# A change to a kernel

A Trainium2 kernel in raw Bass. Each change is traced through the code before it is run; then its result is given, and at the end why.

## The inputs

From the reference program:

~~~python
D_MODEL = 1024
BATCH = 1
SEQ = 256
DEPTH = 2
CHUNK = 64
Q_BLOCK = 128
A_HEADS = 8
A_HEAD_DIM = 64
A_WIDTH = A_HEADS * A_HEAD_DIM
IDX_HEADS = 8
IDX_DIM = 64
TOPK_MAX = 256
B_WIDTH = 512
B_GROUPS = 8
SHORT_CONV = 3
C_WIDTH = 512
POOL_WINDOWS = (2, 4, 8, 16)
C_GROUPS = len(POOL_WINDOWS)
C_GROUP_DIM = C_WIDTH // C_GROUPS
D_HEADS = 8
D_NOPE = 64
D_ROPE = 32
D_V = 64
Q_LORA = 384
KV_LORA = 256
ROPE_BASE = 10000.0
D_FF = 2816
FFN_CONV = 3
LN_EPS = 1e-5
RMS_EPS = 1e-6
DN_ALPHA = (2 * DEPTH) ** 0.25
DN_BETA = (8 * DEPTH) ** -0.25
NEG = -1e30
EVEN_SIZES = (A_WIDTH, A_WIDTH, A_WIDTH, IDX_HEADS * IDX_DIM, IDX_DIM, IDX_HEADS,
              B_WIDTH, B_WIDTH, B_WIDTH)
EVEN_IN = sum(EVEN_SIZES)
EVEN_OUT = A_WIDTH + B_WIDTH
ODD_SIZES = (C_WIDTH, Q_LORA, KV_LORA, D_ROPE)
ODD_IN = sum(ODD_SIZES)
ODD_OUT = C_WIDTH + D_HEADS * D_V
N_EVEN = (DEPTH + 1) // 2
N_ODD = DEPTH // 2
DEPTH_2 = 1
HEAD_DIM = 64
N_HEADS_SB = 8
N_HEADS_FOX = 8
N_HEADS_MOBA = 8
def setup_inputs(seed=0):
    out = dict(first_inputs(seed))
    for name, value in second_inputs(seed + 1).items():
        if name != "x":
            out[name + "_2"] = value
    return out
def setup_inputs(seed=0):
    import zlib
    import numpy as np
    out = dict(_drawn_inputs(seed))
    spreads = {}
    factors = {'ada_b': 3.943,
     'ln_mix_g': 3.239,
     'ln_mix_b': 2.726,
     'ln_ffn_g': 3.396,
     'ln_ffn_b': 3.044,
     'q_norm_g': 8.0,
     'w_uq': 3.067,
     'kv_norm_g': 8.0,
     'norm_mix_2': 4.403,
     'norm_mlp_2': 9.459,
     'norm_final_2': 7.376}
    for name, (base, spread) in spreads.items():
        noise = np.random.default_rng([zlib.crc32(name.encode()), seed]).standard_normal(out[name].shape)
        drawn = base * np.exp(spread * noise) if base else spread * noise
        out[name] = __import__('jax').numpy.asarray(drawn.astype(out[name].dtype))
    for name, factor in factors.items():
        out[name] = (out[name] * factor).astype(out[name].dtype)
    return out
~~~

## The kernel

This version passes the check below. Parts that the changes do not touch are left out, as marked.

~~~python
from contextlib import ExitStack
import numpy as np
import concourse.bass as bass
from concourse import mybir
ALU = mybir.AluOpType
ACT = mybir.ActivationFunctionType
AX = mybir.AxisListType
F32 = mybir.dt.float32
F32R = mybir.dt.float32r
P = 128
S = 256
TT = S // P
D = 1024
KD = D // P
# ... lines 15 to 18 left out
D_FF = 2816
NB_FF = D_FF // P
# ... lines 21 to 38 left out
UC = 256
CHUNKW = KD * UC
AC = 512
MOD_BLOCKS = 6 * D // AC
CONST_AT = {}
def shape_constants():
# ... lines 45 to 55 left out
        inside = (back >= 0) & (back < w)
        bands.append(inside / w - np.eye(P))
        bands.append(inside[:, 0:PAD] / np.minimum(s[:, 0:PAD] + 1, w) - np.eye(P)[:, 0:PAD])
        bands.append(((P + back)[:, 0:PAD] < w) / w)
    parts = {
        "ident": np.eye(P),
        "ones": np.ones((P, P)),
        "suffix": (t >= s).astype(np.float32),
        "past_T": np.concatenate([np.where(t < s, 0.0, NEG), zero, np.where(t < s, 0.0, NEG)], 1),
        "causal": np.concatenate([zero, causal], 1),
        "chunk": np.concatenate([zero, chunk], 1),
        "dist_chunk": np.concatenate([t - s + P, np.abs(t - s) - BIG * (chunk < 0) * -1.0], 1),
        "dist_causal": np.concatenate([t - s + P, np.where(s <= t, t - s, BIG)], 1),
        "rope": cs,
        "bands": np.concatenate(bands, 1),
    }
    at = 0
    cols = []
    for name, a in parts.items():
        CONST_AT[name] = (at, at + a.shape[1])
        at += a.shape[1]
        cols.append(a.astype(np.float32))
    return np.ascontiguousarray(np.concatenate(cols, 1))
N_CONST = shape_constants().shape[1]
N_BAND = P + 2 * PAD
N_KEPT = N_CONST - len(WINDOWS) * N_BAND
DSA, MLA, FOX, MOBA = range(4)
ATT_SET = {DSA: 0, MLA: 0, FOX: 0, MOBA: 1}
def build(nc, W, consts, out):
    units = []
    def unit(name, src, c0, n, nkt):
        units.append(dict(name=name, width=nkt * n, n=n, nkt=nkt, src=src, c0=c0, kind="cols"))
        return len(units) - 1
    def slot(g):
        return CHUNKW // 2 * (g // 2 % 2) if units[g]["width"] <= CHUNKW // 2 and units[g]["name"] != "ffn2" else 0
    def before(g):
        a, w = slot(g), units[g]["width"]
        p = g - 2
        while p >= 0 and not (slot(p) < a + w and a < slot(p) + units[p]["width"]):
# ... lines 95 to 101 stand in the diff
    G_QKV = {DSA: [unit("qkv", ev_in, UC * j, UC, KD) for j in range(6)]}
    G_CX = []
    for b in range(4):
        G_CX.append(len(units))
        units.append(dict(name="cx", width=CHUNKW, src=ev_in, c0=(2632 + P * b, 3144 + P * b), kind="pair"))
    G_BG = [unit("bg", ev_in, 2120 + UC * j, UC, KD) for j in range(2)]
    G_EO = [unit("ev_out", W["ev_w_out"][0], UC * j, UC, KD) for j in range(4)]
    def ffn_units(f, w_up, nb, half):
        g0 = len(units)
        for b in range(nb):
            if half:
                units.append(dict(name="ffn", width=CHUNKW, src=w_up, c0=(P * b, half + P * b), kind="pair"))
            else:
                units.append(dict(name="ffn2", width=KD * P, n=P, nkt=KD, src=w_up, c0=P * b, kind="cols"))
        return g0
    FFN_G0 = [ffn_units(0, W["ffn_w_up"][0], NB_FF, D_FF)]
    G_Z = [unit("z", od_in, 512, 256, KD), unit("z", od_in, 768, 256, KD), unit("z", od_in, 1024, 160, KD)]
    G_U = [unit("u", od_in, UC * j, UC, KD) for j in range(2)]
    uq = W["w_uq"][0].rearrange("k (h c) -> k h c", h=HEADS)
    ukv = W["w_ukv"][0].rearrange("k (h c) -> k h c", h=HEADS)
    def head_unit(name, src, h0, nh, c0, nc_, nkt):
        units.append(dict(name=name, width=nkt * nh * nc_, n=nh * nc_, nh=nh, hc=nc_, h0=h0, c0=c0, nkt=nkt,
                          src=src, kind="heads"))
        return len(units) - 1
    G_QR = head_unit("qr", uq, 0, 8, 64, 32, 3)
    G_QN, G_KN = [], []
    for j in range(2):
        G_QN.append(head_unit("qn", uq, 4 * j, 4, 0, 64, 3))
        G_KN.append(head_unit("kn", ukv, 4 * j, 4, 0, 64, 2))
    G_VV = [head_unit("vv", ukv, 4 * j, 4, 64, 64, 2) for j in range(2)]
    G_OO = [unit("od_out", W["od_w_out"][0], UC * j, UC, KD) for j in range(4)]
    FFN_G0.append(ffn_units(1, W["ffn_w_up"][1], NB_FF, D_FF))
    G_F = unit("f", w2in, 3072, P, KD)
    G_QKV[FOX] = [unit("qkv", w2in, 1536 + UC * j, UC, KD) for j in range(6)]
    G_QKV[MOBA] = [unit("qkv", w2in, 3080 + UC * j, UC, KD) for j in range(6)]
    G_QKVS = [unit("qkv", w2in, UC * j, UC, KD) for j in range(6)]
    G_GATE = [unit("gate", w2in, 4616 + UC * j, UC, KD) for j in range(12)]
    G_LIFT = {}
    BRANCHES = (1, 2, 0)
# ... lines 141 to 143 left out
    G_WO = [unit("out2", W["w_out_2"][0], UC * j, UC, KD) for j in range(4)]
    FFN_G0.append(ffn_units(2, W["w_up_2"][0], NB_FF2, 0))
    NU = len(units)
    FFN_NB = [NB_FF, NB_FF, NB_FF2]
    FFN_D0 = [0, NB_FF, 2 * NB_FF]
# ... lines 149 to 155 left out
    def att_turns(a):
        for h in range(HEADS):
            turn(("score", a, h), h % 4)
            turn(("tr", a, h), h % 4)
            if h % 2 == 0:
                turn(("pv", a, h // 2), 6 if a == DSA else 6 + h // 2 % 2)
# ... lines 162 to 174 left out
    att_turns(DSA)
# ... lines 176 to 180 left out
    ffn_turns(0)
    turn(("modc", 1, 0), 6)
    ht_turns(2)
    for half in range(2):
        turn(("modr", 1, 0, half), half)
    turn("latT0", 0)
    turn("latT1", 1)
    turn("latT2", 6)
    turn("krT", 7)
    for i in range(2):
        turn(f"band{i}", 6 + i)
    for i in range(2):
        turn(f"mix{i}", 6 + i)
    turn("qrT", 3)
    att_turns(MLA)
    turn(("modc", 1, 1), 7)
    turn(("last", 1), 3)
    ht_turns(3)
    ffn_turns(1)
    ht_turns(4)
    turn("ccol", 6)
    att_turns(FOX)
    att_turns(MOBA)
    for st in range(HEADS + 2):
        if st < HEADS:
            turn(("z", st), st % 2)
        if 1 <= st <= HEADS:
            turn(("sfx", st - 1), 2 + (st - 1) % 2)
        if st >= 2 and st % 2 == 0:
            turn(("pv", "stick", st // 2 - 1), 6 + (st // 2 - 1) % 2)
    turn(("last", 2), 3)
    ht_turns(5)
    ffn_turns(2)
    ctx = ExitStack()
    with ctx:
        def sb(name, shape, dt=F32):
            return ctx.enter_context(nc.sbuf_tensor(name, shape, dt))
        def sem(name):
            return ctx.enter_context(nc.semaphore(name))
# ... lines 220 to 226 stand in the diff
        hh = sb("h_hi", [P, KD, S], F32R)
        hl = sb("h_lo", [P, KD, S], F32R)
        hf = sb("h_full", [P, KD, S])
        yh = sb("y_hi", [P, KD, S], F32R)
        yl = sb("y_lo", [P, KD, S], F32R)
        att = sb("att", [P, 2, 3072])
        ada1 = sb("ada1", [P, CHUNKW])
        cst = sb("consts", [P, N_KEPT])
        work = sb("work", [P, 3072])
        grow = sb("gate_rows", [P, 2, D])
        cols = sb("cols", [P, 512])
        small = sb("small", [P, 256])
        def C(name):
            return cst[:, CONST_AT[name][0]:CONST_AT[name][1]]
        ident, ones = C("ident"), C("ones")
        ada = [att[:, 1, 0:CHUNKW], ada1[:, :], att[:, 0, 0:CHUNKW], accg[:, 4 * D:4 * D + CHUNKW]]
        kiT = att[:, 1, 2304:2560]
        hff = hf[:, :, :].rearrange("p k t -> p (k t)")
        qiT = hf[:, 0:4, :]
        ybc = hf[:, 0:4, :]
        def qT(a):
            return att[:, a, 0:1024].rearrange("p (b t) -> p b t", b=4)
        def kT(a):
            return att[:, a, 1024:2048].rearrange("p (b t) -> p b t", b=4)
        def vv(a):
            return att[:, a, 2048:3072].rearrange("p (t n) -> p t n", t=TT)
        lnrow = att[:, 0, 0:2 * D].rearrange("p (a n) -> p a n", a=2)
        xn = att[:, 1, 0:TT * D].rearrange("p (t n) -> p t n", t=TT)
        mixed = att[:, 1, 0:2 * S].rearrange("p (k t) -> p k t", k=2)
        stage = [work[:, P * i:P * (i + 1)] for i in range(4)]
        stage_c = work[0:KD, 512:512 + P]
        PCOLS = 101
        ev_conv = cols[:, 0:12]
        pool_scale = cols[:, 12:16]
        q_gain = cols[:, 16:19]
        kv_gain = cols[:, 19:21]
        mix_gain = cols[:, 21:29]
        mlp_gain = cols[:, 29:37]
        modT = cols[:, 37:37 + 64].rearrange("p (l j) -> p l j", l=2)
# ... lines 266 to 286 left out
        wi = small[:, 64:80]
        top8 = small[:, 80:88]
        bnst = small[:, 168:216].rearrange("p (t a) -> p t a", t=2)
        mv = small[:, 112:116].rearrange("p (t a) -> p t a", t=2)
        var = small[:, 116:120]
        rstd = small[:, 120:124]
        ssq = small[:, 124:126]
        half_neg = small[:, 216:220]
        ccol = small[:, 128:144].rearrange("p (t h) -> p t h", t=2)
        bfor = small[0:8, 144:145]
        table_scratch = small[:, 152:153]
        fold = small[:, 220:228]
        sqs = small[:, 164:168]
        zrow = accg[:, 0:1344].rearrange("p (t n) -> p t n", t=TT)
        urow = accg[:, 1344:2368].rearrange("p (t n) -> p t n", t=TT)
        bandm = accg[:, 2368:2368 + 4 * N_BAND].rearrange("p (g n) -> p g n", g=4)
        pooled = accg[:, 3008:4032].rearrange("p (g n) -> p g n", g=4)
        qrow = work[:, 1536:2048].rearrange("p (t n) -> p t n", t=TT)
        rt = [work[:, 2048:2176], work[:, 2176:2304]]
        qrot = work[:, 2304:2816].rearrange("p (t n) -> p t n", t=TT)
        krot = work[:, 2816:3072].rearrange("p (t n) -> p t n", t=TT)
        pool_w = ada1[:, 0:512].rearrange("p (g n) -> p g n", g=4)
        qrT = att[:, 1, 0:512].rearrange("p (b t) -> p b t", b=2)
        krT = att[:, 1, 512:768]
        sq_scr = att[:, 1, 768:768 + Q_LORA]
        latn = att[:, 1, 1152:1152 + 1280].rearrange("p (t n) -> p t n", t=TT)
        downf = down[:, :, :, :].rearrange("p a b n -> p (a b n)")
        lat_h = downf[:, 0:1280].rearrange("p (k t) -> p k t", k=5)
        lat_l = downf[:, 1280:2560].rearrange("p (k t) -> p k t", k=5)
        gates = accg[:, :].rearrange("p (k t) -> p k t", k=24)
        o_h = [yh[:, 0:4, :], yh[:, 4:8, :], downf[:, 0:1024].rearrange("p (k t) -> p k t", k=4)]
        o_l = [yl[:, 0:4, :], yl[:, 4:8, :], downf[:, 1024:2048].rearrange("p (k t) -> p k t", k=4)]
        f_t = [hf[0:8, i, :] for i in range(4)]
        spare_h, spare_l = (a[:, 4:8, :].rearrange("p k t -> p (k t)") for a in (yh, yl))
        act_spare = yh[:, 2, :], yl[:, 2, :]
        SPARE = [sum((NB_FF, NB_FF)[:f + 1]) - 1 for f in range(2)]
        def down_home(d):
            if d in SPARE:
                return spare_h, spare_l
            return down[:, d % 2, 0, :], down[:, d % 2, 1, :]
# ... lines 327 to 333 stand in the diff
        hi_up, lo_up, hi_dn, lo_dn = sem("hi_up"), sem("lo_up"), sem("hi_dn"), sem("lo_dn")
        down_done = sem("down_done")
        c_in, stage_in, const_in, x_in, ln_in, pw_in, out_done = (sem(n) for n in (
            "c_in", "stage_in", "const_in", "x_in", "ln_in", "pool_w_in", "out_done"))
        grow_in = [sem(f"gate_rows_in{i}") for i in range(2)]
        dve_chain, act_chain, pool_chain = sem("dve_chain"), sem("act_chain"), sem("pool_chain")
        cond_exp, ada_acc = sem("cond_exp"), sem("ada_acc")
        mod_done, mod_row, gate_rows = sem("mod_done"), sem("mod_row"), sem("gate_rows")
        gate_sum, gate_copied = sem("gate_sum"), sem("gate_copied")
        row_ready, h_hi, x_scaled, x_ready = (sem(n) for n in ("row_ready", "h_hi", "x_scaled", "x_ready"))
        h_lo_pool, h_lo_dve = sem("h_lo_pool"), sem("h_lo_dve")
        var_ready, rstd_ready = sem("var_ready"), sem("rstd_ready")
        idx_relu, wi_rows, bg_ready = sem("idx_relu"), sem("wi_rows"), sem("bg_ready")
        max_ready, exp_done, pv_done, o_hi = (sem(n) for n in ("max_ready", "exp_done", "pv_done", "o_hi"))
        cg_ready, yb_hi = sem("cg_ready"), sem("yb_hi")
        tap_done, gate_done, silu_done, prod_done, act_hi, act_lo = (sem(n) for n in (
            "tap_done", "gate_done", "silu_done", "prod_done", "act_hi", "act_lo"))
        lat_sq, lat_norm, lat_hi = sem("lat_sq"), sem("lat_norm"), sem("lat_hi")
        pool_hi, rot_ready, band_in = (sem(n) for n in ("pool_hi", "rot_ready", "band_in"))
        f_log, c_ready = sem("f_log"), sem("c_ready")
        z_ready, soft_log, w_ready = sem("z_ready"), sem("soft_log"), sem("w_ready")
        final_sq, final_gain, out_ready = sem("final_sq"), sem("final_gain"), sem("out_ready")
        gate_ready, mix_ready, mix_hi = sem("gate_ready"), sem("mix_ready"), sem("mix_hi")
        ATT_N = {DSA: 0, MLA: 1, FOX: 2, MOBA: 3, "stick": 4}
# ... lines 358 to 364 stand in the diff
            b, _, k = turns[name]
            eng.wait_ge(bank_full[b], k)
            return bank[b]
        def evacuated(eng, name):
            b, k, _ = turns[name]
            eng.wait_ge(bank_free[b], k + 1)
        def free(name):
            return bank_free[turns[name][0]]
        def unit_full(eng, g):
            eng.wait_ge(bank_full[4 + g % 2], g // 2 + 1)
            return bank[4 + g % 2]
        def unit_evacuated(eng, g):
            eng.wait_ge(bank_free[4 + g % 2], g // 2 + 1)
        def unit_free(g):
            return bank_free[4 + g % 2]
        class Chain:
            def __init__(self, eng, semaphore):
                self.eng, self.sem, self.base, self.k = eng, semaphore, 0, 0
            def mark(self, ins):
                self.k += 1
                ins.then_inc(self.sem, 1)
                return self.k
            def need(self, k):
                self.eng.wait_ge(self.sem, self.base + k)
            def __call__(self, ins):
                self.need(self.mark(ins))
            def enter(self, i, first, per):
                self.start = self.base + self.k
                self.base, self.k = i * per + (self.start - first * per), 0
            def leave(self, iterations, per):
                assert self.k == per, (self.k, per)
                self.base, self.k = self.start + iterations * per, 0
        POWERS = [("even", 0), ("even", 1), ("ffn", 0, 0), ("ffn", 0, 1), "latent", ("odd", 0), ("odd", 1), ("ffn", 1, 0),
                  ("ffn", 1, 1), ("rms", 0), ("rms", 1), ("out2", 0), ("out2", 1), ("final", 0), ("final", 1)]
        def powered(eng, name):
            eng.wait_ge(rstd_ready, POWERS.index(name) + 1)
        def highs(n, kt):
            return kt // 2 + 1 if n == 0 else 4 + KD * (n - 1) + kt + 1
        LATENT_BANKS = ((0, 2), (2, 4), (4, 5))
# ... lines 404 to 409 left out
        FILL = {DSA: halves(G_CX + G_BG, (3, 1, 2, 1, 2, 1, 1, 1)),
                MLA: [[(g, 1) for g in G_KN[1:] + G_VV], [], [(G_OO[0], (0, 1))], [], [(G_OO[0], (2, 3))], [(G_OO[0], (4,))], [], [(G_OO[0], (5,))]],
                FOX: halves(G_QKV[MOBA], (3, 1, 2, 1, 2, 1, 1, 1)), MOBA: halves(G_QKVS, (3, 1, 2, 1, 2, 1, 1, 1)),
# ... lines 413 to 417 left out
        MOD_PE = (2, 3)
# ... lines 419 to 422 left out
        SUM_ATT = [9, 10, 11, 12]
        SUM_EVEN = [13, 14, 15]
        MOD_FFN = 16
        SUM_AFTER = [MOD_FFN + NB_FF - 1 + i for i in range(3)]
        MOD_FFN1 = MOD_FFN + NB_FF + 2
        def half_at(a):
            a += 2 * len(MOD_PE) if a >= MOD_START else 0
            return a // (2 * MOD_BLOCKS), a // 2 % MOD_BLOCKS, a % 2
        def block_at(layer, j):
            i = (j + 2 * layer) % MOD_BLOCKS if layer or j < MOD_BLOCKS - 2 else j - (MOD_BLOCKS - 2)
            return slice(AC * i, AC * (i + 1))
        def summed(eng, layer, j):
            n = 2 * (MOD_BLOCKS * layer + j + 1)
            eng.wait_ge(ada_acc, n if n <= MOD_START else n - 2 * len(MOD_PE))
        block = ctx.enter_context(nc.Block())
        def rows(a):
            return a.rearrange("a (b n) -> (a b) n", n=P)
        STAGED = [(stage[0][0:12, :], rows(W["ev_conv_w"][0])), (stage[0][12:16, :], rows(W["pool_scale"])),
                  (stage[0][16:19, :], rows(W["q_norm_g"])), (stage[0][19:21, :], rows(W["kv_norm_g"])),
                  (stage[0][21:29, :], rows(W["norm_mix_2"])), (stage[0][29:37, :], rows(W["norm_mlp_2"])),
                  (stage[1], rows(W["ffn_conv_w"][0])[0:P, :]), (stage[2], rows(W["ffn_conv_w"][1])[0:P, :]),
                  (stage[3][0:4, :], rows(W["ffn_conv_w"][0])[P:132, :]),
                  (stage[3][4:8, :], rows(W["ffn_conv_w"][1])[P:132, :]),
                  (bfor, W["b_forget_2"].rearrange("a n -> n a"))]
        for a, name in enumerate(("ln_mix_g", "ln_mix_b", "ln_ffn_g", "ln_ffn_b")):
            STAGED.append((stage[3][8 + 16 * a:24 + 16 * a, :], W[name].rearrange("l (k n) -> (l k) n", n=P)))
        for layer in range(2):
            for part in range(2):
                r0, at = 24 * part, 37 + 32 * layer + 16 * part
                STAGED.append((stage[0][at:at + 16, :], rows(W["ada_b"][layer:layer + 1, P * r0:P * (r0 + 16)])))
        def ada_half(a):
            return half_of(*half_at(a))
        def half_of(layer, j, half):
            return W["ada_w"][layer][AC * half:AC * (half + 1), AC * j:AC * (j + 1)].rearrange("(t p) n -> p t n", p=P)
        def load_gates(eng, layer, w):
            eng.dma_start(grow[:, w, :], W["ada_b"][layer:layer + 1, (3 * w + 2) * D:(3 * w + 3) * D]
                          .partition_broadcast(P)).then_inc(grow_in[layer], 16)
        @block.sync
        def _(sp_):
            def load_unit(g):
# ... lines 463 to 470 stand in the diff
                        src = u["src"][:, u["c0"][a]:u["c0"][a] + P].rearrange("(t p) n -> p t n", p=P)
                        sp_.dma_start(dst[:, :, a, :], src).then_inc(landed, 16)
                elif u["kind"] == "heads":
                    nkt, n = u["nkt"], u["n"]
                    for t in range(nkt):
                        dst = raw[s][:, at + t * n:at + (t + 1) * n].rearrange("p (h c) -> p h c", h=u["nh"])
                        src = u["src"][t * P:(t + 1) * P, u["h0"]:u["h0"] + u["nh"], u["c0"]:u["c0"] + u["hc"]]
# ... lines 478 to 484 stand in the diff
                        sp_.dma_start(dst[:, a:b, :], src[:, a:b, :]).then_inc(landed, 16)
            def load_mod(e):
                if e >= 2:
                    sp_.wait_ge(mod_done, e - 1)
                s = e % 2
                dst, src = ada[2 + s].rearrange("p (t n) -> p t n", t=KD // 2), half_of(0, MOD_PE[e // 2], s)
                if e < 3:
                    sp_.dma_start(dst, src).then_inc(mod_in[s], 16)
                else:
                    for i in range(2):
                        sp_.dma_start(dst[:, 2 * i:2 * i + 2, :], src[:, 2 * i:2 * i + 2, :]).then_inc(mod_in[1 + i], 16)
            def load_ada(a):
                s = a % 2
                if a >= 2:
                    sp_.wait_ge(ada_acc, a - 1)
                sp_.dma_start(ada[s].rearrange("p (t n) -> p t n", t=KD // 2), ada_half(a)).then_inc(ada_in[s], 16)
            for a in range(MOD_START):
                load_ada(a)
                load_mod(a)
                if a == MOD_START - 2:
                    sp_.dma_start(x[:, :, :], W["x"][0].rearrange("(t p) n -> p t n", p=P)).then_inc(x_in, 16)
            for g in range(2):
                load_unit(g)
            for a in SUM_FIRST:
                load_ada(a)
            early = {G_KI: SUM_EARLY[0], G_QKV[DSA][0]: SUM_EARLY[1], G_QKV[DSA][2]: SUM_IDX, G_QKV[DSA][3]: SUM_ATT[0],
                     G_QKV[DSA][4]: SUM_ATT[1]}
            for g in range(G_KI, G_EO[-1] + 1):
                load_unit(g)
                if g in early:
                    load_ada(early[g])
                if g == G_QKV[DSA][1]:
                    i1 = CONST_AT["ones"][1]
                    sp_.dma_start(cst[:, i1:], consts[:, i1:N_KEPT]).then_inc(const_in, 16)
            for k in range(2):
                load_unit(FFN_G0[0] + k)
            def load_up(f, b, i, k):
                g0 = FFN_G0[f]
                s, u = (g0 + k) % 2, units[g0]
                sp_.wait_ge(lo_up, b + (g0 - 1))
                if u["kind"] == "pair":
                    dst = raw[s][:, :].rearrange("p (t a n) -> p t a n", t=KD, a=2)
                    for a in range(2):
                        src = u["src"][:, bass.ds(b * P + a * D_FF, P)].rearrange("(t p) n -> p t n", p=P)
                        sp_.dma_start(dst[:, :, a, :], src).then_inc(raw_in[s], 16)
                else:
                    dst = raw[s][:, 0:KD * P].rearrange("p (t n) -> p t n", t=KD)
                    for a in range(2):
                        src = u["src"][a * 512:(a + 1) * 512, bass.ds(b * P, P)].rearrange("(t p) n -> p t n", p=P)
# ... lines 534 to 539 stand in the diff
            def load_all_ffn(f):
                if f == 0:
                    load_ada(MOD_FFN)
                if f == 1:
                    sp_.wait_ge(pv_done, att_count(MLA, HEADS - 1))
                    load_ada(MOD_FFN1)
                if f > 0:
                    for k in range(2):
                        load_up(f, k, 0, k)
                load_down(f, 0, 0)
                with sp_.Fori(1, FFN_NB[f] // 2) as i:
                    for k in range(2):
                        load_up(f, 2 * i + k, i, k)
                        load_down(f, 2 * i + (k - 1), 1 - k)
                load_down(f, FFN_NB[f] - 1, 1)
            load_all_ffn(0)
            for g in G_Z + G_U[:1]:
                load_unit(g)
            load_ada(SUM_AFTER[2])
            evacuated(sp_, ("modc", 1, 0))
            sp_.dma_start(bandm, consts[:, N_KEPT:].rearrange("p (g n) -> p g n", g=4)).then_inc(band_in, 16)
            for g in G_U[1:]:
                load_unit(g)
            for g in range(G_QR, G_KN[0] + 1):
                load_unit(g)
            sp_.wait_ge(ada_acc, SUM_AFTER[2] + 1)
            sp_.dma_start(pool_w, W["pool_w"][0].rearrange("g c d -> c g d")).then_inc(pw_in, 16)
            for g in range(G_QN[1], G_OO[-1] + 1):
                load_unit(g)
            load_all_ffn(1)
            for g in range(G_F, FFN_G0[2]):
                load_unit(g)
            load_all_ffn(2)
            for tt, c, ready in ((0, slice(0, D), (row_ready, 13)), (1, slice(0, D // 2), (out_ready, 1)),
                                 (1, slice(D // 2, D), (row_ready, 14))):
                sp_.wait_ge(*ready)
                sp_.dma_start(out[0, P * tt:P * (tt + 1), c], xn[:, tt, c]).then_inc(out_done, 16)
            sp_.wait_ge(out_done, 16 * 3)
        raw_loads = [0] * len(raw_in)
        raw_need = []
        for g, u in enumerate(units):
            raw_loads[landing(g)] += 16 * (u["nkt"] if u["kind"] == "heads" else 2)
            raw_need.append(raw_loads[landing(g)])
        @block.gpsimd
        def _(pool):
            def lo_unit(g):
# ... lines 586 to 588 left out
                w = slice(slot(g), slot(g) + units[g]["width"])
                nc.gpsimd.tensor_tensor(ul[g % 2][:, w], raw_home(g)[:, w], uh[g % 2][:, w].bitcast(F32),
                                        ALU.subtract).then_inc(lo_up, 1)
            def lo_down(d):
                pool.wait_ge(hi_dn, d + 1)
                hi, lo = down_home(d)
                nc.gpsimd.tensor_tensor(lo, rawd[d % 2][:, :], hi.bitcast(F32), ALU.subtract).then_inc(lo_dn, 1)
            def power(name, src, dst, eps):
                n, w = POWERS.index(name), dst.shape[1]
                pool.wait_ge(var_ready, n + 1)
                nc.gpsimd.tensor_scalar(dst, src, eps, None, ALU.add).then_inc(pool_chain, 1)
                pool.wait_ge(pool_chain, n + 2)
                nc.gpsimd.tensor_tensor(dst, dst, half_neg[:, 0:w], ALU.pow).then_inc(rstd_ready, 1)
# ... lines 602 to 623 left out
            def ffn(f):
                g0, d0, nb = FFN_G0[f], FFN_D0[f], FFN_NB[f]
                w = units[g0]["width"]
                def body(i, k):
# ... lines 628 to 630 left out
                    nc.gpsimd.tensor_tensor(ul[s][:, 0:w], raw[s][:, 0:w], uh[s][:, 0:w].bitcast(F32),
                                            ALU.subtract).then_inc(lo_up, 1)
                    pool.wait_ge(hi_dn, b + (d0 + 2))
                    nc.gpsimd.tensor_tensor(down[:, 1 - k, 1, :], rawd[1 - k][:, :], down[:, 1 - k, 0, :].bitcast(F32),
                                            ALU.subtract).then_inc(lo_dn, 1)
# ... lines 636 to 641 left out
            for dst, src in STAGED:
                pool.dma_start(dst, src).then_inc(stage_in, 16)
# ... lines 644 to 646 left out
            for g in range(2, G_EO[-1] + 2):
# ... lines 648 to 650 left out
            lo_unit(G_EO[-1] + 2)
            h_low(1)
            lo_down(FFN_D0[0])
# ... lines 654 to 667 left out
            lo_down(FFN_D0[1])
            ffn(1)
            lo_unit(G_F + 1)
            powers(("ffn", 1), spread, LN_EPS)
            powers(("rms",), total, D * RMS_EPS)
            for g in range(G_F + 2, G_WO[-1] + 2):
# ... lines 674 to 676 left out
            lo_unit(G_WO[-1] + 2)
            lo_down(FFN_D0[2])
            ffn(2)
            powers(("final",), total, D * RMS_EPS)
        @block.scalar
        def _(act):
            link = Chain(act, act_chain)
            def hi_unit(g):
                if g >= NU:
                    return
                s, w = g % 2, slice(slot(g), slot(g) + units[g]["width"])
                act.wait_ge(raw_in[landing(g)], raw_need[g])
                if before(g) >= 0:
                    act.wait_ge(bank_full[4 + s], before(g) // 2 + 1)
                nc.scalar.activation(uh[s][:, w], raw_home(g)[:, w], ACT.Copy).then_inc(hi_up, 1)
            def hi_down(d):
# ... lines 693 to 696 left out
                nc.scalar.activation(down_home(d)[0], rawd[s][:, :], ACT.Copy).then_inc(hi_dn, 1)
            def h_high(n, columns, scale, shift):
# ... lines 699 to 717 left out
                for q in range(4):
# ... lines 719 to 721 left out
                    for i in range(2):
                        kt = 2 * q + i
                        dst, src = hh[:, kt, :], o[:, S * i:S * (i + 1)]
                        if shift is None:
                            ins = nc.scalar.activation(dst, src, ACT.Copy, scale=scale[:, kt:kt + 1])
                        else:
                            ins = nc.scalar.activation(dst, src, ACT.Identity, scale=scale[:, kt:kt + 1],
                                                       bias=shift[:, kt:kt + 1])
                        ins.then_inc(h_hi, 1)
            def evac(g, dst, scale=1.0, then=None):
                b = unit_full(act, g)
                nc.scalar.activation(dst, b[:, :].rearrange("p (k t) -> p k t", k=2), ACT.Copy, scale=scale
# ... lines 734 to 758 left out
            def attention(a, filler):
# ... lines 760 to 764 left out
                for p in range(PAIRS):
                    for h in (2 * p, 2 * p + 1):
                        evac_pt(a, h)
                    if p and a == DSA:
                        out_high(a, p - 1)
                    if p == 1 and a == DSA:
# ... lines 771 to 774 left out
                    if p and a != DSA:
# ... lines 776 to 786 left out
            def ffn(f, after_blocks=None):
                g0, d0, nb = FFN_G0[f], FFN_D0[f], FFN_NB[f]
                w = units[g0]["width"]
                half = units[g0]["kind"] == "pair"
                act0 = sum(FFN_NB[:f])
                def body(i, k, fixed):
                    b, s = 2 * i + k, (g0 + k) % 2
                    prod = bank[6][:, S * k:S * (k + 1)]
                    def act_high():
                        dst = act_spare[0] if fixed and d0 + b in SPARE else acth[k]
                        nc.scalar.activation(dst, prod, ACT.Copy).then_inc(act_hi, 1)
# ... lines 798 to 813 left out
                    elif fixed:
                        hi_unit(g0 + b + 2)
                    else:
                        act.wait_ge(raw_in[s], i * 32 + raw_need[g0 + 2 + k])
                        nc.scalar.activation(uh[s][:, 0:w], raw[s][:, 0:w], ACT.Copy).then_inc(hi_up, 1)
# ... lines 819 to 837 left out
                    elif fixed:
                        hi_down(d0 + b + 1)
                    else:
                        act.wait_ge(rawd_in[1 - k], i * 16 + (16 * ((d0 + k + 1) // 2) + 16))
                        act.wait_ge(down_done, b + d0)
                        nc.scalar.activation(down[:, 1 - k, 0, :], rawd[1 - k][:, :], ACT.Copy).then_inc(hi_dn, 1)
# ... lines 844 to 873 left out
            evac_qkv(G_QKV[DSA][0], 0, 0)
            for h in range(HEADS):
                b = full(act, ("idx", h))
                nc.scalar.activation(b[:, 0:384], b[:, 0:384], ACT.Relu).then_inc(idx_relu, 1)
                if h == 3:
                    evac_qkv(G_QKV[DSA][1], 0, 1)
            for j in range(2, 6):
                evac_qkv(G_QKV[DSA][j], 0, j)
# ... lines 882 to 905 left out
            attention(DSA, even_filler)
            load_sum(SUM_EVEN[1])
            for j, g in enumerate(G_EO):
# ... lines 909 to 912 left out
            hi_down(FFN_D0[0])
# ... lines 914 to 922 left out
            at = 0
            for g in G_Z:
                n = units[g]["n"]
                b = unit_full(act, g)
                nc.scalar.activation(zrow[:, :, at:at + n], b[:, 0:2 * n].rearrange("p (t n) -> p t n", t=TT),
# ... lines 928 to 930 left out
                at += n
# ... lines 932 to 997 left out
            hi_down(FFN_D0[1])
# ... lines 999 to 1004 left out
            unit_evacuated(act, G_F)
            hi_unit(G_F + 2)
            evac_qkv(G_QKV[FOX][0], 0, 0)
# ... lines 1008 to 1010 left out
            for j, g in enumerate(G_QKV[FOX][1:]):
                evac_qkv(g, 0, j + 1)
            attention(FOX, lambda g: evac_qkv(g, 1, g - G_QKV[MOBA][0]))
# ... lines 1014 to 1050 left out
            for g in G_WO:
                other(g)
            hi_down(FFN_D0[2])
            h_high(5, "stage", mlp_gain, None)
            ffn(2)
            for j in range(4):
                tt, c = j // 2, slice(512 * (j % 2), 512 * (j % 2 + 1))
                evacuated(act, ("acc", 2, j))
                nc.scalar.activation(hff[:, 512 * j:512 * (j + 1)], x[:, tt, c], ACT.Square, accum_out=sqs[:, j:j + 1]
# ... lines 1060 to 1064 left out
            for tt, c in ((0, slice(0, D)), (1, slice(D // 2, D))):
# ... lines 1066 to 1069 left out
        def _(pe):
# ... lines 1071 to 1086 left out
            def unit_cols(g, mh, ml, blocks=(0, P), ready=None, part=None):
                o = bank[4 + g % 2] if part else unit_begin(g)
                s, n = g % 2, units[g].get("n", UC)
                nkt = units[g].get("nkt", KD)
                for i, c in enumerate(blocks):
                    if part not in (None, i):
                        continue
                    for kt in range(nkt):
                        if ready and i == 0:
                            pe.wait_ge(*ready(kt))
                        a = slice(slot(g) + kt * n + c, slot(g) + kt * n + c + P)
# ... lines 1098 to 1100 left out
                        else:
                            mm = product(o[:, S * i:S * (i + 1)], uh[s][:, a], ul[s][:, a], mh[:, kt, :], ml[:, kt, :],
                                         kt == 0, kt == nkt - 1)
                    if i == 0:
                        pe.wait_ge(lo_up, g + 1)
                        for kt in range(nkt):
                            a = slice(slot(g) + kt * n + c, slot(g) + kt * n + c + P)
                            mm = nc.tensor.matmul(o[:, 0:S], ul[s][:, a], mh[:, kt, :], start=False, stop=kt == nkt - 1)
                if part != 0:
                    mm.then_inc(bank_full[4 + s], 1)
            def unit_rows(g, sth, stl, ready=None, order=None, part=None):
                o = bank[4 + g % 2] if part else unit_begin(g)
                s, n = g % 2, units[g].get("n", UC)
                order = order or range(units[g].get("nkt", KD))
                for tt in range(TT):
                    if part not in (None, tt):
                        continue
                    for i, kt in enumerate(order):
                        if ready and tt == 0:
                            pe.wait_ge(*ready(kt))
                        a, t = slice(slot(g) + kt * n, slot(g) + kt * n + n), slice(P * tt, P * (tt + 1))
# ... lines 1122 to 1127 left out
                    if tt == 0:
                        pe.wait_ge(lo_up, g + 1)
                        for i, kt in enumerate(order):
                            nc.tensor.matmul(c, sth[:, kt, t], ul[s][:, slot(g) + kt * n:slot(g) + kt * n + n],
# ... lines 1132 to 1134 left out
            def last_rows(g, name, sth, stl, ready=None, order=None):
                own, other, s = unit_begin(g), begin(name), g % 2
                order = order or range(KD)
                for tt in range(TT):
                    c, t = (other, own)[tt][:, 0:UC], slice(P * tt, P * (tt + 1))
                    for i, kt in enumerate(order):
                        if ready and tt == 0:
                            pe.wait_ge(*ready(kt))
                        a = slice(slot(g) + kt * UC, slot(g) + (kt + 1) * UC)
                        nc.tensor.matmul(c, sth[:, kt, t], uh[s][:, a], start=i == 0, stop=False)
                        nc.tensor.matmul(c, stl[:, kt, t], uh[s][:, a], start=False, stop=False)
                    if tt == 0:
                        pe.wait_ge(lo_up, g + 1)
                    for i, kt in enumerate(order):
                        a = slice(slot(g) + kt * UC, slot(g) + (kt + 1) * UC)
# ... lines 1150 to 1153 left out
            def second_unit(g, rows=False):
                o, s, w = unit_begin(g), g % 2, units[g].get("n", UC)
                for weight in (uh, ul):
                    if weight is ul:
                        pe.wait_ge(lo_up, g + 1)
                    for i in range(2):
                        c = o[:, w * i:w * (i + 1)] if rows else o[:, S * i:S * (i + 1)]
                        for kt in range(KD):
                            a = slot(g) + kt * w
# ... lines 1163 to 1172 left out
            def h_low_ready(n, kt):
# ... lines 1174 to 1176 left out
                elif n > 3:
                    evacuated(pe, ("ht", n, q))
                elif q < 3:
# ... lines 1180 to 1182 left out
            def first_units(n, gs, rows=False, low_last=False):
                parts = []
                for g in gs:
                    o, w = unit_begin(g), units[g].get("n", UC)
                    for i in range(TT if rows else w // P):
                        parts.append((g, o[:, w * i:w * (i + 1)] if rows else o[:, S * i:S * (i + 1)], w, i))
                if not low_last:
                    for g in gs:
                        pe.wait_ge(lo_up, g + 1)
                def multiply(part, kt, weight, h, start=False, stop=False):
                    g, o, w, i = part
                    a = slot(g) + kt * w
# ... lines 1195 to 1209 left out
                if low_last:
                    for g in gs:
                        pe.wait_ge(lo_up, g + 1)
# ... lines 1213 to 1225 left out
            def first_pair(n, g):
                unit_begin(g)
                pe.wait_ge(lo_up, g + 1)
                def multiply(u, i, kt, weight, h, start=False, stop=False):
                    a = slot(u) + kt * UC + P * i
# ... lines 1231 to 1249 left out
                pe.wait_ge(lo_up, g + 2)
# ... lines 1251 to 1266 left out
            def mod_columns(layer, parts, first=True, js=range(16)):
                name = ("modc", layer, parts[0])
                o = begin(name) if first else bank[turns[name][0]]
                for i, part in enumerate(parts):
                    for j in js:
# ... lines 1272 to 1276 left out
                        elif j % 4 == 0:
# ... lines 1278 to 1293 left out
            def late_rows(f):
                for half in range(2):
                    g = FFN_G0[f] + NB_FF - 2 + half
# ... lines 1297 to 1307 left out
            def scores(a, p):
# ... lines 1309 to 1311 left out
                one = a in (DSA, MOBA)
# ... lines 1313 to 1363 left out
            def ffn(f):
                g0, d0, nb = FFN_G0[f], FFN_D0[f], FFN_NB[f]
                n = units[g0].get("n", UC)
                act0 = sum(FFN_NB[:f])
                def up(i, k):
                    b, s = 2 * i + k, (g0 + k) % 2
                    pe.wait_ge(lo_up, b + (g0 + 1))
# ... lines 1371 to 1376 left out
                def downward(i, k, first, last, tts=range(TT)):
                    b = 2 * i + k
                    pe.wait_ge(lo_dn, b + (d0 + 1))
# ... lines 1380 to 1437 left out
            unit_cols(G_QKV[DSA][0], hh, hl)
# ... lines 1439 to 1445 left out
            for p in range(PAIRS):
# ... lines 1447 to 1455 left out
                if p == 1:
                    unit_cols(G_QKV[DSA][1], hh, hl)
            for g in G_QKV[DSA][2:4]:
                unit_cols(g, hh, hl)
            for g in G_QKV[DSA][4:6]:
                unit_rows(g, hh, hl)
            for g in G_QKV[DSA][2:4]:
                unit_evacuated(pe, g)
            pe.wait_ge(const_in, 16)
            attention(DSA, lambda g, part: unit_cols(g, hh, hl, part=part), G_QKV[DSA][4:6])
            mod_rows(0, 0)
            def even_ready(kt):
# ... lines 1468 to 1470 left out
                b, k, _ = turns["pv", DSA, kt]
                return bank_free[b], k + 1
            for g in G_EO[:-1]:
                unit_rows(g, yh, yl, order=(4, 5, 6, 7, 0, 1, 2, 3), ready=even_ready)
            last_rows(G_EO[-1], ("last", 0), yh, yl)
# ... lines 1476 to 1546 left out
            def odd_part(g, kts):
                o, s = unit_begin(g) if kts[0] == 0 else bank[4 + g % 2], g % 2
                parts = [(o[:, UC * tt:UC * (tt + 1)], slice(P * tt, P * (tt + 1))) for tt in range(TT)]
                def low_weights(kt):
                    a = slice(slot(g) + kt * UC, slot(g) + (kt + 1) * UC)
                    for c, t in parts:
                        nc.tensor.matmul(c, yh[:, kt, t], ul[s][:, a], start=False, stop=False)
                if kts[0]:
                    pe.wait_ge(lo_up, g + 1)
# ... lines 1556 to 1558 left out
                for kt in kts:
# ... lines 1560 to 1562 left out
                    a = slice(slot(g) + kt * UC, slot(g) + (kt + 1) * UC)
# ... lines 1564 to 1587 left out
            first_units(4, [G_F, G_QKV[FOX][0]])
            second_unit(G_QKV[FOX][1])
            for j, g in enumerate(G_QKV[FOX]):
# ... lines 1591 to 1603 left out
            for g in G_QKV[FOX][2:4]:
                unit_evacuated(pe, g)
            attention(FOX, projection(G_QKV[MOBA]), G_QKV[FOX][4:6])
            for g in G_QKV[MOBA][2:4]:
                unit_evacuated(pe, g)
            attention(MOBA, projection(G_QKVS), G_QKV[MOBA][4:6])
# ... lines 1610 to 1652 left out
            for g in G_WO[:-1]:
                unit_rows(g, hh, hl, ready=mixed_ready)
            last_rows(G_WO[-1], ("last", 2), hh, hl)
# ... lines 1656 to 1659 left out
        def _(dve):
            link = Chain(dve, dve_chain)
            V = nc.vector
            def modulation_add(s, kt, q, acc, out_):
                w, dst = ada[s][:, AC * q:AC * (q + 1)], out_ if kt == KD - 1 else acc
                if kt == 0:
                    return V.tensor_scalar(dst, w, cond[:, 0:1], None, ALU.mult)
                return V.scalar_tensor_tensor(dst, w, cond[:, kt:kt + 1], acc, ALU.mult, ALU.add)
# ... lines 1668 to 1715 left out
            def h_columns(n, scale, shift):
                if n == 1:
                    dve.wait_ge(lo_up, FFN_G0[0] + 1)
                def whole(q):
                    o = full(dve, ("ht", n, q))
                    for i in range(2):
                        kt = 2 * q + i
                        dst, src = hf[:, kt, :], o[:, S * i:S * (i + 1)]
                        if shift is None:
                            ins = V.tensor_scalar(dst, src, scale[:, kt:kt + 1], None, ALU.mult)
                        else:
                            ins = V.tensor_scalar(dst, src, scale[:, kt:kt + 1], shift[:, kt:kt + 1], ALU.mult, ALU.add)
# ... lines 1728 to 1792 left out
            def soft(a, h):
                o = full(dve, ("score", a, h))
                marks = []
                for tt, (c0, n) in enumerate(((0, P), (P, S))):
# ... lines 1797 to 1799 left out
                    if a == DSA:
                        ins = V.scalar_tensor_tensor(ps, distm[:, c0:c0 + n], -SLOPES[h], ps, ALU.mult, ALU.add)
                    elif a == MOBA:
                        ins = V.scalar_tensor_tensor(ps, table("dist_causal"), -SLOPES[h], ps, ALU.mult, ALU.add)
                    elif a == FOX:
# ... lines 1805 to 1828 left out
            def attention(a, between=None, middle=None):
# ... lines 1830 to 1833 left out
                for p in range(PAIRS):
                    if middle and p:
                        middle(p)
                    if p and a == DSA:
# ... lines 1838 to 1844 left out
                    if p and a != DSA:
# ... lines 1846 to 1887 left out
            def ffn(f, after_block=None):
                g0, d0, nb = FFN_G0[f], FFN_D0[f], FFN_NB[f]
                half = units[g0]["kind"] == "pair"
                act0 = sum(FFN_NB[:f])
                mod0 = (MOD_FFN, MOD_FFN1, 0)[f]
                def body(i, k, mod):
# ... lines 1894 to 1926 left out
                    hi, lo = act_spare if isinstance(b, int) and d0 + b in SPARE else (acth[k], actl[k])
# ... lines 1928 to 2059 left out
            attention(DSA, dsa_between, dsa_middle)
# ... lines 2061 to 2063 left out
            mixer_residual(G_EO, 0, ("last", 0), lambda j: [modulation_half(a, bank[7][:, :]) for a in SUM_EVEN[1:][j:j + 1]])
# ... lines 2065 to 2080 left out
            def rotate(src, dst, heads, tt):
# ... lines 2082 to 2087 left out
                link(V.tensor_tensor(dst[:, :, 0:16], a, b, ALU.subtract))
                link(V.tensor_tensor(a, x2, cos, ALU.mult))
                link(V.tensor_tensor(b, x1, sin, ALU.mult))
                return V.tensor_tensor(dst[:, :, 16:32], a, b, ALU.add)
# ... lines 2092 to 2129 left out
            rms_rows(("rms",), D ** 0.5)
            h_columns(4, mix_gain, None)
            o = unit_full(dve, G_F)
            dve.wait_ge(stage_in, 16 * len(STAGED))
            V.tensor_scalar(f_t[0], o[0:8, 0:S], bfor, None, ALU.add).then_inc(unit_free(G_F), 1)
# ... lines 2135 to 2183 left out
            mixer_residual(G_WO, None, ("last", 2), None, lambda tt: rms_rows(("out2",), 1.0, (tt,)))
# ... lines 2185 to 2189 left out
            for tt, c in ((0, slice(0, D)), (1, slice(D // 2, D))):
                V.scalar_tensor_tensor(xn[:, tt, c], x[:, tt, c], D ** 0.5, lnrow[:, 0, c], ALU.mult, ALU.mult
                                       ).then_inc(final_gain, 1)
            powered(dve, ("final", 1))
            c = slice(0, D // 2)
            link(V.tensor_scalar(rstd[:, 2:3], rstd[:, 1:2], D ** 0.5, None, ALU.mult))
# ... lines 2196 to 2201 left out
def kernel(**inputs):
# ... lines 2203 to 2212 left out
    out = nc.dram_tensor("out_0", (1, S, D), F32, kind="ExternalOutput").ap()
# ... lines 2214 to 2216 left out
~~~

## The check

Each version is built for the chip and then run in the instruction-level simulator with its race detector on. The run must end, and the outputs must be finite and agree with the reference within bounds. A version can fail by a data race, a semaphore race, a deadlock, NaN or inf, wrong values, a read of memory that it has not written, or a refusal by the build. The simulator fills memory that was never written with NaN and refuses most reads of bytes that still belong to an earlier tile. The race detector takes semaphore waits and drains, with what follows from them, as order. Queue order serves between TensorE's matmuls and transposes, except in the row-tile case below; on another engine it does not order a compute instruction's write after an earlier compute instruction's read, whatever the distance. It also counts as data races, when nothing orders them, two engines on one PSUM bank and 32-partition quadrant, reads included; two matmuls from different row tiles of one tiling mode into one bank and quadrant; and two Pool instructions in which different Q7 cores both read or both write the same 16 partitions, the cores being counted from each operand's start partition. A wait on an engine's compute instruction covers its earlier compute instructions. Most reads of SBUF or PSUM bytes last written under another tensor's name are refused, padding included.

## Change 1, to the kernel above

~~~diff
--- before.py
+++ after.py
@@ -95,7 +95,16 @@
             p -= 2
         return p
     def landing(g):
-        return 4 if g == FFN_G0[0] else g % 2 + 2 * (slot(g) > 0)
+        return 4 if g == FFN_G0[0] else 5 if third(g) else g % 2 + 2 * (slot(g) > 0)
+    def third(g):
+        return any(a <= g < z and (g - a) % 3 == 0 for a, z in ((G_QKV[DSA][0], G_EO[0]), (G_F + 2, G_WO[0])))
+    def raw_before(g):
+        a, w = slot(g), units[g]["width"]
+        for p in range(g - 1, -1, -1):
+            same = third(p) if third(g) else not third(p) and p % 2 == g % 2
+            if same and (third(g) or slot(p) < a + w and a < slot(p) + units[p]["width"]):
+                return p
+        return -1
     ev_in, od_in, w2in = W["ev_w_in"][0], W["od_w_in"][0], W["w_in_2"][0]
     G_QI = [unit("qi", ev_in, 1536 + UC * j, UC, KD) for j in range(2)]
     G_KI = unit("ki", ev_in, 1984, 192, KD)
@@ -220,7 +229,8 @@
         raw = [sb(f"raw{i}", [P, CHUNKW]) for i in range(2)]
         uh = [sb(f"unit_hi{i}", [P, CHUNKW], F32R) for i in range(2)]
         ul = [sb(f"unit_lo{i}", [P, CHUNKW], F32R) for i in range(2)]
-        rawd = [sb(f"raw_down{i}", [P, D]) for i in range(2)]
+        rawd_both = sb("raw_down", [P, 2 * D])
+        rawd = [rawd_both[:, D * i:D * (i + 1)] for i in range(2)]
         down = sb("down", [P, 2, 2, D], F32R)
         accg = sb("accg", [P, 6 * D])
         x = sb("x", [P, TT, D])
@@ -327,7 +337,7 @@
         bank = [ctx.enter_context(nc.psum_tensor(f"bank{i}", [P, 512], F32)) for i in range(8)]
         bank_full = [sem(f"bank_full{i}") for i in range(8)]
         bank_free = [sem(f"bank_free{i}") for i in range(8)]
-        raw_in = [sem(f"raw_in{i}") for i in range(5)]
+        raw_in = [sem(f"raw_in{i}") for i in range(6)]
         rawd_in = [sem(f"rawd_in{i}") for i in range(2)]
         ada_in = [sem(f"ada_in{i}") for i in range(2)]
         mod_in = [sem(f"mod_in{i}") for i in range(3)]
@@ -358,7 +368,7 @@
         ATT_OUT = {DSA: (yh[:, 0:4, :], yl[:, 0:4, :]), MLA: (yh[:, 4:8, :], yl[:, 4:8, :]),
                    FOX: (o_h[1], o_l[1]), MOBA: (o_h[2], o_l[2]), "stick": (o_h[0], o_l[0])}
         def raw_home(g):
-            return hff if g == FFN_G0[0] else raw[g % 2]
+            return hff if g == FFN_G0[0] else rawd_both if third(g) else raw[g % 2]
         def att_count(a, h):
             return HEADS * ATT_N[a] + h + 1
         def full(eng, name):
@@ -463,8 +473,10 @@
                 u, s, at, landed = units[g], g % 2, slot(g), raw_in[landing(g)]
                 if g == FFN_G0[0]:
                     sp_.wait_ge(bg_ready, 2)
-                elif before(g) >= 0:
-                    sp_.wait_ge(lo_up, before(g) + 1)
+                elif raw_before(g) >= 0:
+                    sp_.wait_ge(lo_up, raw_before(g) + 1)
+                if g == G_F + 2:
+                    sp_.wait_ge(lo_dn, FFN_D0[2])
                 if u["kind"] == "pair":
                     dst = raw_home(g)[:, :].rearrange("p (t a n) -> p t a n", t=KD, a=2)
                     for a in range(2):
@@ -478,7 +490,7 @@
                         sp_.dma_start(dst, src).then_inc(landed, 16)
                 else:
                     nkt, n = u["nkt"], u["n"]
-                    dst = raw[s][:, at:at + nkt * n].rearrange("p (t n) -> p t n", t=nkt)
+                    dst = raw_home(g)[:, at:at + nkt * n].rearrange("p (t n) -> p t n", t=nkt)
                     src = u["src"][:, u["c0"]:u["c0"] + n].rearrange("(t p) n -> p t n", p=P)
                     m = nkt // 2
                     for a, b in ((0, m), (m, nkt)):
@@ -534,6 +546,8 @@
                         sp_.dma_start(dst[:, 4 * a:4 * a + 4, :], src).then_inc(raw_in[s], 16)
             def load_down(f, b, k):
                 d0 = FFN_D0[f]
+                if isinstance(b, int) and b == 0:
+                    sp_.wait_ge(lo_up, max(g for g in range(FFN_G0[f]) if third(g)) + 1)
                 if not (isinstance(b, int) and d0 + b < 2):
                     sp_.wait_ge(lo_dn, b + (d0 - 1))
                 sp_.dma_start(rawd[k][:, :], FFN_DOWN[f][bass.ds(b * P, P), :]).then_inc(rawd_in[k], 16)
~~~

### Trace

1. Hunks in order.
- Hunk 1: `landing` gains value 5 for `third(g)`. New `third` and `raw_before` are index functions over units.
- Hunk 2: `rawd_both` [P, 2*D] replaces two [P, D] tensors, and `rawd[i]` become column slices of it.
- Hunk 3: `raw_in` grows from 5 to 6 semaphores.
- Hunk 4: `raw_home` returns `rawd_both` for third units.
- Hunk 5: `load_unit` waits `lo_up` by `raw_before`; unit `G_F + 2` also waits `lo_dn` at `FFN_D0[2]`.
- Hunk 6: the cols destination goes through `raw_home`.
- Hunk 7: `load_down` with integer b = 0 waits `lo_up` past the last third unit.

2. Unit numbers. `G_QI` is 0, 1 and `G_KI` 2; `G_QKV[DSA]` 3..8, `G_CX` 9..12, `G_BG` 13, 14, `G_EO` 15..18. FFN 0 is 19..40 (22 blocks), Z 41..43, U 44, 45, QR 46, the QN/KN/VV heads 47..52, OO 53..56, FFN 1 57..78. `G_F` is 79, FOX 80..85, MOBA 86..91, QKVS 92..97, and gates begin at 98. The third units are therefore 3, 6, 9, 12, then 81, 84, 87 and so on below `G_WO[0]`. The lift units stand in left-out lines 141 to 143.

3. Are the names used by `third` bound when it is called? `unit` calls neither `third` nor `landing`; the printed calls stand in the engine blocks and the `raw_need` loop, after all units exist. No early call is visible.

4. Shapes. `rawd_both` is 2048 columns and `CHUNKW` is 8*256 = 2048. Unit 3 (cols) writes `[:, 0:2048]` as 8 by 256. Unit 9 (pair) already writes `raw_home(g)[:, :]`, split 8*2*128 = 2048. `hi_unit` and `lo_unit` both read `raw_home(g)[:, w]`. Heads units still write `raw[s]`, but the printed ones are 46..52, outside both ranges. A half-width lift unit would land at its slot, at most 1024..2048, inside the buffer. The kind of the lift units is not visible.

5. Space and legality. Two 4 KiB tensors become one of 8 KiB per partition, so there is no growth. One semaphore is added; the Trainium skill's overview gives 256 per core, and the named lists stay well below that. A Pool `tensor_tensor` and an ACT copy on fp32 SBUF slices are the same operand kinds as before. `rawd[k][:, :]` slices an access pattern, as `stage` entries already do. Every rawd byte now carries the one name `raw_down`, so no read meets bytes written under a different name.

6. First range: is a raw buffer overwritten too soon?
- Load 3: `raw_before` scans 2, 1, 0, none third, giving -1. There is no wait, and no earlier writer of `rawd_both` is printed.
- Load 4, raw[0]: p = 2, waits `lo_up` 3.
- Load 5, raw[1]: 3 is third and skipped, p = 1, waits 2. That is right, since raw[1] last held unit 1.
- Load 6: p = 3, waits 4.
- Load 7: p = 5, waits 6. Load 8: p = 4 (6 skipped), waits 5.
- Load 9: p = 6, waits 7. Load 10: p = 8, waits 9. Load 11: 9 skipped, p = 7, waits 8. Load 12: p = 9, waits 10.
- Load 13: p = 11. Load 14: 12 skipped, p = 10. Load 15: p = 13.

Every wait names the last occupant. `lo_unit` subtracts `uh` from raw, so it runs after the ACT copy; its own waits are at left-out lines 586 to 588. `lo_up` grows in unit order, so reaching p+1 covers older occupants too.

7. Could weaker waits let something else on the SP queue run early? Between these loads stand `load_ada`, which keeps `sp_.wait_ge(ada_acc, a - 1)`, and the constants load into `cst[:, i1:]`, which is read after `const_in`. Neither printed destination is a raw buffer, and neither leaned on `lo_up`. `uh` reuse is still guarded by `before(g)` in `hi_unit`, which is unchanged.

8. Semaphore 5 counts. `raw_need` uses `landing(g)`: cols and pair add 32 each, so units 3, 6, 9, 12 need 32, 64, 96, 128, then 81 needs 160. The DMA page warns that two transfers on one semaphore can fill each other's count. Here a unit's two halves are waited for as a full 32, and the next unit's DMAs issue only after `lo_up` of the previous third unit, which follows its complete wait. No other increment can meet the wait. The even and odd semaphores lose the third units in issue and in need alike; the loop wait `i * 32 + raw_need[g0 + 2 + k]` takes the new base.

9. First handover, units to down rows. `load_down(0, 0, 0)` waits `lo_up` at max(3, 6, 9, 12) + 1 = 13. Pool's subtraction of 12 is then complete, so rawd[0] is free. Block 1 arrives in the loop as `2 * i + (k - 1)`, not an int; it skips the new test but follows on the same SP queue, and its own wait is `lo_dn` >= 0. The earlier `lo_up` wait covers both halves. For f = 1 the maximum over range(57) is again 12, already satisfied.

10. Second handover, down rows to unit 81. Load 81 finds p = 12, waits 13, then `lo_dn` >= `FFN_D0[2]` = 44. Down rows 0..43 belong to FFN 0 and 1, so 44 means both halves were read by Pool; `lo_down` also waits `hi_dn`, so ACT's reads came first. Could 44 never come? Loads 57..80 and all down loads of FFN 1 precede 81 on SP. ACT's last FFN 1 trips call `hi_unit(79)` and `hi_unit(80)`, not 81; `hi_unit(G_F + 2)` comes later. Pool's `ffn(1)` runs before `lo_unit(G_F + 1)`. Nothing printed in FFN 1 needs unit 81, so there is no cycle.

11. Next trips there. `G_F` has width 1024 and slot 1024*(39 % 2) = 1024, landing 3. Load 82: p = 80, waits 81. Load 83: 81 skipped, p = 79; 1024 < 2048 overlaps, waits 80. Load 84: p = 81, waits 82. Half-width later units, if any, are filtered by the overlap test; a third unit always waits for the previous third one.

12. Last handover. `load_down(2, 0, 0)` waits for the greatest third unit below `G_WO[0]`, plus one. `load_up(2, 0, ...)` already waits `lo_up` at `FFN_G0[2] - 1`, beyond that, so no stall arises. `G_WO` units are not third, so raw[0] and raw[1] hold them and `load_up`'s own wait covers reuse.

13. Weighing. The riskiest new access is the DMA of unit 81 over both rawd halves; `sp_.wait_ge(lo_dn, FFN_D0[2])` closes it. The reverse handover closes with the `lo_up` wait in `load_down`. The doubt left is in unseen lines: the kind of the lift units and any other user of rawd. The forecast is a pass.

Verdict before the run: it passes the check (chance of passing: 88 in 100).

### Result

The version passed the check.

## Why change 1 passed

A near version failed with a semaphore race:

~~~text
SemaphoreRace: Activation (I-2114) waits for semaphore $121 raw_in5 >= 512, which can be met by SP (I-445) (incremented it to 496), SP (I-446) (incremented it to 512) and also by SP (I-454) (incremented it to 528), SP (I-455) (incremented it to 544): on hardware the wait may pass after either.
~~~

From that version to this one:

~~~diff
--- before.py
+++ after.py
@@ -103,5 +103,5 @@
         for p in range(g - 1, -1, -1):
             same = third(p) if third(g) else not third(p) and p % 2 == g % 2
-            if same and slot(p) < a + w and a < slot(p) + units[p]["width"]:
+            if same and (third(g) or slot(p) < a + w and a < slot(p) + units[p]["width"]):
                 return p
         return -1
~~~

All third units land on one semaphore: `landing` gives 5 for each of them, while the other units, except `FFN_G0[0]` with its own 4, are split by parity and by `slot(g) > 0`. Two half-width third units in opposite halves of `rawd_both` share no bytes, yet they share `raw_in[5]`. An overlap test alone therefore protects the data but not the count.

The line that keeps it right is `if same and (third(g) or slot(p) < a + w and a < slot(p) + units[p]["width"]):`, together with `sp_.wait_ge(lo_up, raw_before(g) + 1)`. Each third unit waits for the previous one to be consumed, so only one load is ever in flight on that semaphore.

The near version lacks `third(g) or`. At 32 per unit, units 3, 6, 9, 12 give 128, and 512 is reached at the twelfth unit from 81, which is 114. The next, 117, makes 528 and 544, as the message shows. `slot(114)` would be 1024 and `slot(117)` 0 if both, like 111, are half-width lift units (likely; their lines are left out). Then 117 skips 114 and 111, and its own wait is only for 108.

The message decides the race; the DMA page explains it: two DMAs in flight on one semaphore can fill each other's count.

On a chip. No chip run of this version is shown, and a pass in the simulator leaves that open.

The trace in hindsight. The forecast was right. Step 8 decided it: "the next unit's DMAs issue only after `lo_up` of the previous third unit", supported by step 11's "a third unit always waits for the previous third one". That is exactly what the near version lost.



Step 8 does not say that disjoint slots make `third(g) or` necessary; step 11 mentions the overlap filter without drawing that link. Steps 2, 4, 6 and 13 flagged left-out lines: the lift units, other users of the buffer, and `lo_unit`'s waits. The pass settles for this run, in the simulator, that none of these breaks the check; the kind of the lift units is still not printed.

To carry over. When several loads are moved onto one landing semaphore and a wait counts only some of them, check that each later load is ordered after the counted loads' increments of that semaphore or after the wait that counts them, even where their byte ranges are disjoint.
